# A change to a kernel

A Trainium2 kernel in raw Bass. Each change is traced through the code before it is run; then its result is given, and at the end why.

## The inputs

From the reference program:

~~~python
D_MODEL = 1024
BATCH = 1
SEQ = 256
DEPTH = 2
CTX_LEN = 256
GRID_W = 64
N_EVEN = (DEPTH + 1) // 2
N_ODD = DEPTH // 2
EPS = 1e-6
MLA_HEADS = 8
QK_NOPE = 64
QK_ROPE = 32
QK_HEAD = QK_NOPE + QK_ROPE
V_HEAD = 64
Q_LORA = 256
KV_LORA = 128
MLA_WIDTH = MLA_HEADS * V_HEAD
ROPE_BASE = 10000.0
ATTN_BLOCK = 128
S5_WIDTH = 512
S5_GROUP = 16
S5_GROUPS = S5_WIDTH // S5_GROUP
S5_STATE = 64
S5_MIN_STEP = 1e-3
S5_MAX_STEP = 1e-1
EVEN_IN = Q_LORA + KV_LORA + QK_ROPE + S5_WIDTH
EVEN_OUT = MLA_WIDTH + S5_WIDTH
HY_WIDTH = D_MODEL
FILT_EMB = 33
FILT_BANDS = (FILT_EMB - 1) // 2
FILT_HIDDEN = 64
SHORT_CONV = 3
HY_MIN_DECAY = -math.log(1e-2) / 1.5
HY_MAX_DECAY = -math.log(1e-2) / 0.3
N_EXPERTS = 64
TOP_K = 6
EXPERT_FF = 256
SHARED_FF = 256
ROUTE_SCALE = 2.5
MOE_BLOCK = 256
kernel_name = 'hybrid_mla_s5_hyena_moe_prefix_dit'
~~~

The reference program's inputs, by name, type and shape:

~~~text
x: float32 [1, 256, 1024]
c: float32 [1, 1024]
ctx: float32 [1, 256, 1024]
c_ctx: float32 [1024]
ada_w: float32 [2, 1024, 6144]
ada_b: float32 [2, 6144]
ev_w_in: float32 [1, 1024, 928]
mla_q_norm: float32 [1, 256]
mla_w_uq: float32 [1, 256, 768]
mla_kv_norm: float32 [1, 128]
mla_w_ukv: float32 [1, 128, 1024]
mla_q_qknorm: float32 [1, 96]
mla_k_qknorm: float32 [1, 96]
s5_lam_re: float32 [1, 2, 32, 64]
s5_lam_im: float32 [1, 2, 32, 64]
s5_log_step: float32 [1, 2, 32]
s5_b_re: float32 [1, 2, 32, 64, 16]
s5_b_im: float32 [1, 2, 32, 64, 16]
s5_c_re: float32 [1, 2, 32, 16, 64]
s5_c_im: float32 [1, 2, 32, 16, 64]
s5_d: float32 [1, 512]
s5_glu_w: float32 [1, 512, 512]
s5_glu_b: float32 [1, 512]
ev_w_out: float32 [1, 1024, 1024]
hy_w_in: float32 [1, 1024, 3072]
hy_conv_w: float32 [1, 3, 3072]
hy_conv_b: float32 [1, 3072]
hy_f_w1: float32 [1, 33, 64]
hy_f_b1: float32 [1, 64]
hy_f_w2: float32 [1, 64, 64]
hy_f_b2: float32 [1, 64]
hy_f_w3: float32 [1, 64, 2048]
hy_f_freq: float32 [1, 64]
hy_bias: float32 [1, 1024]
hy_w_out: float32 [1, 1024, 1024]
moe_router_w: float32 [2, 1024, 64]
moe_router_b: float32 [2, 64]
moe_w_gate: float32 [2, 64, 1024, 256]
moe_w_up: float32 [2, 64, 1024, 256]
moe_w_down: float32 [2, 64, 256, 1024]
moe_sh_gate: float32 [2, 1024, 256]
moe_sh_up: float32 [2, 1024, 256]
moe_sh_down: float32 [2, 256, 1024]
~~~

## The kernel

This version passes the check below. Parts that the changes do not touch are left out, as marked.

~~~python
import math
from contextlib import ExitStack
import numpy as np
import concourse.bass as bass
from concourse import mybir
F32 = mybir.dt.float32
U32 = mybir.dt.uint32
BF16 = mybir.dt.bfloat16
ALU = mybir.AluOpType
ACT = mybir.ActivationFunctionType
AX = mybir.AxisListType
P = 128
D = 1024
KD = D // P
L = 256
EPS = 1e-6
HEADS, NOPE, ROPE, VH = 8, 64, 32, 64
QKH = NOPE + ROPE
QL, KVL = 256, 128
G5, C5, N5 = 32, 16, 64
T5 = 8
NCH = 2 * L // T5
XCH = L // T5
NT5 = G5
GP = G5 // 2
TW = T5 * C5
# ... lines 27 to 31 left out
FH, FE = 64, 33
RING = 6
# ... lines 34 to 40 stand in the diff
GU, HT, DN, ACC = 0, 1, 2, 4
OV_SEL, OV_INDEX, OV_TURNED, OV_HIDDEN, OV_HIDDEN_TURNED, OV_ROWS, OVD = 2, 8, 10, 11, 12, 13, 13
# ... lines 43 to 45 left out
ADC = 512
NADC = 2 * 6 * D // ADC
# ... lines 48 to 53 left out
    out, at = {}, 0
    for name, width in widths:
# ... lines 56 to 58 left out
COLS, NCOLS = offsets((("ada_b", 2 * 48 * 2), ("c", KD * 2), ("qn", 2), ("kvn", 1), ("qqk", 1), ("kqk", 1),
# ... lines 60 to 63 left out
CST, NCST = offsets((("ident", P), ("cos", L), ("sin", L), ("swap", QKH), ("eye16", C5), ("pick", 2 * HEADS - 1), ("fold", 2 * 10)))
# ... lines 65 to 68 left out
        self.eng, self.own, self.sem, self.n, self.counts = eng, semaphore, sem, 0, {}
# ... lines 70 to 73 left out
    def then(self, ins, name):
        self.counts[name] = self.counts.get(name, 0) + 1
        ins.then_inc(self.sem(name), 1)
        self.eng.wait_ge(self.sem(name), self.counts[name])
def program(nc, A):
    with ExitStack() as ctx:
        sems = {}
        def sem(name):
            if name not in sems:
                sems[name] = ctx.enter_context(nc.semaphore(name))
            return sems[name]
        NAR = 53120
        ar = ctx.enter_context(nc.sbuf_tensor("arena", [P, NAR], F32))
        ps = ctx.enter_context(nc.psum_tensor("ps", [P, 8, 512], F32))
        scr = {n: nc.dram_tensor(n, sh, F32, kind="Internal").ap()
               for n, sh in (("u_scr", [G5 * C5, T5, NCH]), ("k_scr", [2 * C5, GP, 15 * C5]),
                             ("h_scr", [L, D]))}
# ... lines 91 to 96 left out
        def at(a, width, rows=P):
            return ar[0:rows, a:a + width]
        r_cst, r_cols, r_x, r_h = region(NCST), region(NCOLS), region(KD * L), region(2 * KD * L)
        r_mod, r_ones, r_row, r_sc = region(192), region(P), region(1024), region(16)
        r_eps, r_st, r_flag, r_pad = region(1), region(34), region(2), region(3)
        r_free = top[0]
        ident = at(r_cst, P)
        ones = at(r_ones, P)
        def cst(name, rows=P):
            a, w = CST[name]
            return at(r_cst + a, w, rows)
        def col(name, i=0, n=1, rows=P):
            return at(r_cols + COLS[name][0] + i, n, rows)
        def tiles(a, k, n, rows=P):
            return at(a, k * n, rows).rearrange("p (k t) -> p k t", k=k)
# ... lines 112 to 119 left out
        rkq = at(r_row, 3 * L, HEADS)
        rsx = at(r_row, 512)
        stx = at(r_row + 512, 512)
        ra, rb, rc, rd = region(8192), region(9216), region(4096), region(4096)
        re, rh, rf, rg = region(2048), region(NS5P), region(4096), region(2560)
        ri, rj, rk, rl = region(89 * NT5), region(512), region(2048), region(35 * 64)
# ... lines 126 to 132 stand in the diff
        vt = tiles(ra + 6144, 4, 512)
        w_out = tiles(ra, KD, D)
        bm = at(rb, 4096).rearrange("p (b t r m) -> p b t r m", b=2, t=8, r=2)
# ... lines 136 to 141 left out
        bt = at(rd, 4096).rearrange("p (b r t m) -> p b r t m", b=2, r=2, t=8)
        turn_tmp = tiles(rk, HEADS, L, QKH)
        kk = at(rg, 4 * 240).rearrange("p (i j c) -> p i j c", j=15, c=C5)
        toep = tiles(rd, G5, TW)
        bdr = at(re, NT5 * 32).rearrange("p (t m) -> p t m", m=32)
        bdi = at(re + NT5 * 32, NT5 * 32).rearrange("p (t m) -> p t m", m=32)
# ... lines 148 to 160 left out
        fb_tmp = at(rl + 128, 512).rearrange("p (t c) -> p t c", c=C5)
        sql = tiles(rl + 640, 2, 512)
        sqh = tiles(rl + 640, 3, 512, QKH)
# ... lines 164 to 168 left out
        def s5(name):
            a, w = S5P[name]
            v = at(rh + a, w)
            return v if w == NT5 else v.rearrange("p (t c) -> p t c", c=C5)
        def sm(i, n=1):
            return at(ri + NT5 * i, NT5 * n)
        pw = at(ri + NT5 * 30, 18 * NT5).rearrange("p (r j t) -> p r j t", r=2, j=9)
        fb = at(ri + NT5 * 48, 2 * NT5 * C5).rearrange("p (r t c) -> p r t c", r=2, c=C5)
# ... lines 177 to 261 left out
        def ada_chunk(pe, i):
            c = (i - FIRST) % GROUP
            if i == FIRST + GROUP:
                pe.wait_ge(sem("modc_ready"), 1)
            for half in range(2):
# ... lines 267 to 273 stand in the diff
            pe.wait_ge(sem("adrow_ready"), 2 + n)
            for j in range(4):
                last = pe.matmul(ps[:, 7, 2 * GROUP * j:2 * GROUP * (j + 1)], adline[:, j * P:(j + 1) * P], cst("fold"), start=True, stop=True)
            last.then_inc(sem("ada_turned"), 1)
        def ada_evict(act, f, ch, n):
            act.wait_ge(sem("ada_mm"), FIRST + GROUP * (n + 1))
            ch.then(f(adline, ps[:, 7, :], ACT.Copy), "adrow_ready")
        def ada_copy(act, f, ch, n):
            act.wait_ge(sem("ada_turned"), 2 + n)
            c0 = 4 * (FIRST + GROUP * n)
            ch.then(f(modc[:, c0:c0 + 4 * GROUP].rearrange("p (c j) m -> p j c m", j=4),
                      ps[:, 7, 0:8 * GROUP].rearrange("p (j c m) -> p j c m", j=4, m=2), ACT.Copy), "modc_ready")
# ... lines 286 to 291 left out
        def attend_out(dve, ch, h):
            dve.wait_ge(sem("pv_mm"), h + 1)
            rows = slice((h % 2) * VH, (h % 2 + 1) * VH)
# ... lines 295 to 297 left out
        def _(sp):
# ... lines 299 to 312 stand in the diff
            load(at(rh, NS5P), A["s5p"], "s5p_in")
            load(cx, A["ctxT"], "ctx_in")
            for i in range(FIRST):
                load(ada_first[i], A["ada_w"][i], f"ada_c{i}")
            load(w_in[:, :, 0:UOFF], A["w_in"][:, :, 0:UOFF], "win_in")
# ... lines 318 to 349 stand in the diff
                load(at(rtb, NE), A["router_b"][li:li + 1].broadcast_to([P, NE]), "rw_in")
                load(at(r_mc, NMCST), A["mcst"], "rw_in")
# ... lines 352 to 354 left out
                sp.wait_ge(sem("hrow_ready"), 4 * (li + 1))
                load(scr["h_scr"].rearrange("(t p) n -> p t n", p=P), xg[:, 0:2], "hscr_out")
                sp.wait_ge(sem("idx_ready"), 2 * li + 2)
                load(wring[:, 4], A["w_experts"][li, 4], "w_slot4")
                sp.wait_ge(sem("sh_down"), li + 1)
                load(wring[:, 5], A["w_experts"][li, 5], "w_slot5")
                for e in range(RING, NE):
                    sp.wait_ge(sem("dn_mm"), li * NP + (e - RING) // 2 + 1)
                    load(wring[:, slot_of(e)], A["w_experts"][li, e], f"w_slot{slot_of(e)}")
                sp.wait_ge(sem("dn_mm"), (li + 1) * NP)
                def more(s, i):
                    sp.wait_ge(sem(f"ov_d{li}"), i * OVD + OVD * NE * (s - 1) + 1)
                    sp.dma_start(wring[:, 0], A["w_experts"][li, i]).then_inc(sem(f"ov_w{li}"), 16)
                overflow(li, sp, more)
            moe_loads(0)
            sp.wait_ge(sem("moe_x"), 1)
            for i in range(6):
                if i >= 3:
                    sp.wait_ge(sem("hy_proj"), i - 2)
# ... lines 374 to 379 left out
            sp.wait_ge(sem("hy_proj"), 6)
            load(hyo, A["hy_w_out"], "hyo_in")
            moe_loads(1)
            sp.wait_ge(sem("moe_x"), 2)
            load(A["out"], xT, "out_done")
            sp.wait_ge(sem("out_done"), 16)
        @block.gpsimd
        def _(pool):
# ... lines 388 to 394 left out
            pool.wait_ge(sem("proj_mm"), 7)
# ... lines 396 to 407 left out
            pool.wait_ge(sem("est_ready"), 8)
# ... lines 409 to 412 left out
            for out in (est[:, 0:8], tree[:, 0:4], est[:, 0:2], st[:, 2:3]):
# ... lines 414 to 420 left out
                src = out
# ... lines 422 to 427 left out
            def moe_pool(li):
# ... lines 429 to 442 left out
                def more(s, i):
                    pool.wait_ge(sem(f"ov_d{li}"), i * OVD + OVD * NE * (s - 1) + OV_INDEX)
                    pool.wait_ge(sem(f"ov_t{li}"), i + NE * (s - 1) + 1)
                    pool.tensor_tensor(ov_pad, ones[:, 0:1], ones[:, 0:1], ALU.add).then_inc(sem(f"ov_t{li}"), 1)
# ... lines 447 to 452 left out
        def _(pe):
            def mm(out, lhsT, rhs, start, stop, skip=False):
                return pe.matmul(out, lhsT, rhs, start=start, stop=stop, skip_group_check=skip)
            def sum_squares(src, bank, n):
                for k in range(KD):
# ... lines 458 to 467 stand in the diff
                        j0 = 0 if d == 0 else 1
                        off = (2 * i + d) * TW
                        for b, tab in ((bdr, ctr), (bdi, ctn)):
                            for q in range(4):
                                g = 8 * half + 4 * i + q
# ... lines 473 to 488 stand in the diff
            pe.wait_ge(sem("squared"), 2)
            sum_squares(hT, 0, 512).then_inc(sem("norm_mm"), 1)
            pe.wait_ge(sem("cleared"), 3)
            for i in range(FIRST):
# ... lines 493 to 497 left out
                last.then_inc(sem("ada_mm"), 1)
# ... lines 499 to 503 left out
            for bank, c0, m in ((0, QL, P), (1, QL + KVL - NOPE, QKH)):
                for k in range(KD):
                    if bank == 0:
                        pe.wait_ge(sem("h_ctx"), k + 1)
# ... lines 508 to 534 stand in the diff
                for k in range(2):
                    last = mm(ps[0:QKH, 3 + h // 2, (h % 2) * L:(h % 2 + 1) * L], w_uq[:, k, h * QKH:(h + 1) * QKH], ql[:, k], k == 0, k == 1)
                if h % 2:
                    last.then_inc(sem("head_mm"), 1)
            pe.wait_ge(sem("kvl_normed"), 1)
            pe.wait_ge(sem("bm_evicted"), 8)
            for h in range(HEADS):
# ... lines 542 to 621 stand in the diff
                    pe.wait_ge(sem("exp_done"), n - 2)
                mm(ps[:, score_bank[n % 3], :], qh[:, h, t * P:(t + 1) * P], kh[:, h], True, True).then_inc(sem("scores_done"), 1)
# ... lines 624 to 631 left out
            def s5_outputs(j):
                if j == 0:
                    pe.wait_ge(sem("scan_done"), 2)
                    pe.wait_ge(sem("toep_in"), 16 * 2 * T5)
# ... lines 636 to 640 left out
                for g0 in (4 * j, 4 * j + 2):
                    for g in (g0, g0 + 1):
                        mm(out_of(g), U[:, g, XCH:2 * XCH], toep[:, g], True, False)
                    for d in range(2):
                        j0 = 1 - d
                        for r, tab in ((0, ctr), (1, ctn)):
                            for g in (g0, g0 + 1):
                                rows = slice((g % 2) * N5, (g % 2 + 1) * N5)
# ... lines 649 to 654 left out
            for n in range(2 * HEADS):
# ... lines 656 to 660 left out
                for k in range(4):
                    last = pe.transpose(ps[:, 2 + n % 2, k * P:(k + 1) * P], prob[:, n % 3, k * P:(k + 1) * P], ident)
                last.then_inc(sem("pT_mm"), 1)
# ... lines 664 to 699 stand in the diff
                    last = mm(ps[:, j // 2, (j % 2) * L:(j % 2 + 1) * L], w_out[:, k, j * P:(j + 1) * P], zT[:, k - 4], False, k == KD - 1, skip=True)
                last.then_inc(sem("mix_mm"), 1)
            def moe_pe(li):
                def turn(out, in_, one, first):
                    return mm(out, in_, one, True, True) if first else pe.transpose(out, in_, one)
                def gate_up_half(n, k0):
                    for k in range(k0, k0 + 4):
                        for g in range(2):
                            rows = slice(g * S, (g + 1) * S)
# ... lines 709 to 721 left out
                sum_squares(sqX, 4, L).then_inc(sem("norm_mm"), 1)
# ... lines 723 to 758 left out
                mm(ps[:, 0, 2 * NE:3 * NE], ones, m1_, False, True).then_inc(sem("pos_mm"), 1)
# ... lines 760 to 843 left out
            sum_squares(sqX, 6, L).then_inc(sem("norm_mm"), 1)
# ... lines 845 to 911 left out
        def _(act):
            ch = Chain(act, sem("act_chain"), sem)
            def f(out, in_, func, **kw):
                return act.activation(out, in_, func, **kw)
            act.wait_ge(sem("small_in"), 32)
            act.wait_ge(sem("cleared"), 1)
            ch.then(f(scz[:, :, 2 * GROUP - 2:2 * GROUP], col("c", 0, 16).rearrange("p (k m) -> p k m", m=2), ACT.Silu), "sc_ready")
            def rms(bank, n, count, name, rows=P, width=D, out=None):
                act.wait_ge(sem(name), count)
                return f(out if out is not None else stx[:, 0:n], ps[0:rows, bank, 0:n], ACT.Sqrt, scale=1.0 / width, bias=at(r_eps, 1, rows))
# ... lines 922 to 931 left out
            act.wait_ge(sem("cleared"), 1)
            ch.then(rms(0, 512, 1, "norm_mm", out=rs0), "rms_ready")
            act.wait_ge(sem("ada_mm"), FIRST)
            ch.then(f(adrow, ps[:, 4, :], ACT.Copy), "adrow_ready")
            act.wait_ge(sem("first_mod"), 1)
            for k in range(KD):
                f(hT[:, k, L:2 * L], hT[:, k, L:2 * L], ACT.Identity, scale=scol(0, 1, k), bias=scol(0, 0, k)).then_inc(sem("h_x"), 1)
            act.wait_ge(sem("proj_mm"), 1)
            ch.then(f(kvl, ps[:, 0, :], ACT.Copy), "kvl_evicted")
            act.wait_ge(sem("proj_mm"), 2)
            ch.then(f(krl, ps[0:QKH, 1, :], ACT.Copy), "kvl_evicted")
            act.wait_ge(sem("proj_mm"), 3)
            ch.then(f(ql.rearrange("p k t -> p (k t)"), ps[:, 2, :], ACT.Copy), "kvl_evicted")
            ch.then(f(sql[:, 0], ql.rearrange("p k t -> p (k t)"), ACT.Square), "squared")
            ch.then(f(sql[:, 1], kvl, ACT.Square), "squared")
# ... lines 947 to 1004 stand in the diff
                act.wait_ge(sem("max_done"), n + 1)
                if n >= 3:
                    act.wait_ge(sem("pT_mm"), n - 2)
# ... lines 1008 to 1029 stand in the diff
                ch.then(rms(4, L, 4 + 2 * li, "norm_mm"), "rms_ready")
                act.wait_ge(sem("logits"), li + 1)
# ... lines 1032 to 1037 left out
                def turned_rows(n):
                    act.wait_ge(sem("tx_mm"), li * NP + n + 1)
                    f(xgT[:, n % 2, 0:4].rearrange("p k t -> p (k t)"), ps[:, DN, :], ACT.Copy).then_inc(sem("xt_act"), 1)
                turned_rows(0)
                for n in range(NP):
# ... lines 1043 to 1049 left out
                    f(yb[:, 0, 512:], ps[:, DN + 1, :], ACT.Copy).then_inc(sem("y_act"), 1)
                    act.wait_ge(sem("y_dve"), 2 * (li * NP + n) + 1)
                    f(yb[:, 1], yr, ACT.Copy).then_inc(sem("y_act"), 1)
# ... lines 1053 to 1088 left out
        def _(dve):
            ch = Chain(dve, sem("dve_chain"), sem)
            tt, ts, stt = dve.tensor_tensor, dve.tensor_scalar, dve.scalar_tensor_tensor
            M, AD, SU = ALU.mult, ALU.add, ALU.subtract
            ch(dve.memset(at(r_eps, 1), EPS))
            ch.then(dve.memset(at(rz, KD * (4 * GROUP - 2)), 0.0), "cleared")
            ch(dve.memset(bdr.rearrange("p t m -> p (t m)"), 0.0))
            ch(dve.memset(bdi.rearrange("p t m -> p (t m)"), 0.0))
            dve.memset(ps[:, 4, :], 0.0).then_inc(sem("cleared"), 1)
            dve.wait_ge(sem("small_in"), 32)
            dve.tensor_reduce(cst("fold"), ident.rearrange("p (g m) -> p m g", m=32)[:, 0:2 * GROUP], AX.X, ALU.add).then_inc(sem("cleared"), 1)
            dve.wait_ge(sem("s5_step"), 1)
            def cmul(o, a, b, t):
                ch(tt(t, a[1], b[1], M))
                ch(tt(o[0], a[0], b[0], M))
                ch(tt(o[0], o[0], t, SU))
                ch(tt(t, a[1], b[0], M))
                ch(tt(o[1], a[0], b[1], M))
                ch(tt(o[1], o[1], t, AD))
# ... lines 1108 to 1140 left out
            ch(dve.tensor_copy(B8[:, 1], pw[:, 1, 8]))
            dve.wait_ge(sem("rms_ready"), 1)
# ... lines 1143 to 1164 stand in the diff
            ch.then(ts(mod[:, 0, 1], mod[:, 0, 1], 1.0, None, AD), "first_mod")
            rms_n = [3]
            def inv_rms(n):
                rms_n[0] += 1
                dve.wait_ge(sem("rms_ready"), rms_n[0])
# ... lines 1170 to 1173 left out
            def modulated(dst, li, m, jsh):
                for k in range(KD):
# ... lines 1176 to 1181 stand in the diff
                for d in range(2):
                    gs = slice(4 * q, 4 * q + 4)
                    def B(r):
                        return fb[:, r].rearrange("p (g d) c -> p g d c", d=2)[:, gs, d].unsqueeze(2).broadcast_to([P, 4, T5, C5])
                    def W(r):
                        v = pw[:, r, 0:8].rearrange("p j (g d) -> p g d j", d=2)[:, gs, d]
                        v = v[:, :, ::-1] if d == 0 else v
                        return v.unsqueeze(3).broadcast_to([P, 4, T5, C5])
                    o = [bt[:, q % 2, r].rearrange("p (g d) (j c) -> p g d j c", d=2, c=C5)[:, :, d] for r in range(2)]
                    ch(tt(bt_tmp, B(1), W(1), M))
                    ch(tt(o[0], B(0), W(0), M))
                    ch(tt(o[0], o[0], bt_tmp, SU))
                    ch(tt(bt_tmp, B(1), W(0), M))
                    ch(tt(o[1], B(0), W(1), M))
                    ins = tt(o[1], o[1], bt_tmp, AD)
                    ch(ins) if d == 0 else ch.then(ins, "bt_ready")
# ... lines 1198 to 1226 left out
            dve.wait_ge(sem("rms_ready"), 2)
# ... lines 1228 to 1230 left out
            dve.wait_ge(sem("rms_ready"), 3)
            ch(dve.reciprocal(stx, stx))
            ch.then(stt(kvl, kvl, col("kvn"), stx, M, M), "kvl_normed")
# ... lines 1234 to 1263 stand in the diff
                ch(tt(t1, a, state, M))
# ... lines 1265 to 1280 stand in the diff
                    ch(dve.tensor_reduce(at(r_st + 32, 1), ps[:, score_bank[n % 3], :], AX.X, ALU.max))
                    ch.then(ts(at(r_st + n, 1), at(r_st + 32, 1), -QKH ** -0.5, None, M), "max_done")
# ... lines 1283 to 1522 left out
    cos, sin = np.ones((QKH, L), np.float32), np.zeros((QKH, L), np.float32)
    cos[NOPE:] = np.repeat(np.cos(ang), 2, 0)
    sin[NOPE:] = np.repeat(np.sin(ang), 2, 0)
    swap = np.zeros((QKH, QKH), np.float32)
# ... lines 1527 to 1535 left out
def hyena_constants():
# ... lines 1537 to 1542 left out
    C, S = np.cos(w).astype(np.float32), np.sin(w).astype(np.float32)
# ... lines 1544 to 1566 left out
    def put(name, v, rows=P):
# ... lines 1568 to 1621 left out
    A = {k[3:]: nc.dram_tensor(k, v.shape, mybir.dt.from_np(v.dtype), kind="ExternalInput").ap() for k, v in arrays.items()}
# ... lines 1623 to 1627 left out
~~~

## The check

Each version is built for the chip and then run in the instruction-level simulator with its race detector on. The run must end, and the outputs must be finite and agree with the reference within bounds. A version can fail by a data race, a semaphore race, a deadlock, NaN or inf, wrong values, a read of memory that it has not written, or a refusal by the build. The simulator fills memory that was never written with NaN and refuses most reads of bytes that still belong to an earlier tile.

## Change 1, to the kernel above

~~~diff
--- before.py
+++ after.py
@@ -34,7 +34,7 @@
 S = 64
 NP = NE // 2
 FIRST, GROUP = 4, 10
-FILL_AT, OUT_AT = 10, 18
+SECOND, THIRD, FILL_AT, OUT_AT = 9, 12, 15, 21
 CTAB_STEPS, ODD_AT = 24, 9
 SG = 8
 GD = 3
@@ -126,7 +126,9 @@
         rz = region(KD * (4 * GROUP - 2))
         scz = tiles(rz, KD, 4 * GROUP - 2)
         ada_first = [tiles(a, KD, ADC) for a in (rb, rb + 4096, rc, rd)]
-        ada_half = at(re, 4096).rearrange("p (h k n) -> p h k n", h=2, k=4)
+        def ada_half(i, half):
+            a = rb if i < SECOND else r_h if i < THIRD else re
+            return tiles(a + half * 4 * ADC, 4, ADC)
         w_in = tiles(ra, KD, EVIN)
         kh = tiles(ra, HEADS, 2 * L, QKH)
         qh = tiles(ra + 4096, HEADS, L, QKH)
@@ -267,7 +269,7 @@
                 pe.wait_ge(sem(f"ada_in{half}"), 16 * (i - FIRST + 1))
                 for k in range(4):
                     a = 2 * (GROUP - 1 - c)
-                    last = pe.matmul(ps[32 * k:32 * k + 2 * GROUP, 7, :], scz[:, 4 * half + k, a:a + 2 * GROUP], ada_half[:, half, k],
+                    last = pe.matmul(ps[32 * k:32 * k + 2 * GROUP, 7, :], scz[:, 4 * half + k, a:a + 2 * GROUP], ada_half(i, half)[:, k],
                                      start=c == 0 and half == 0, stop=c == GROUP - 1 and half == 1, skip_group_check=True)
                 last.then_inc(sem("ada_used" if half == 0 else "ada_mm"), 1)
         def ada_turn(pe, n):
@@ -299,14 +301,16 @@
             def load(dst, src, name, n=16):
                 sp.dma_start(dst, src).then_inc(sem(name), 16)
             def ada_load(i):
+                if i == FIRST:
+                    sp.wait_ge(sem("ada_mm"), 1)
+                elif i == SECOND:
+                    sp.wait_ge(sem("proj_mm"), 7)
+                elif i == THIRD:
+                    sp.wait_ge(sem("kk_mm"), 2)
                 for half in range(2):
-                    if i == FIRST:
-                        sp.wait_ge(sem("kk_mm"), 2)
-                    elif half == 0:
-                        sp.wait_ge(sem("ada_used"), i - FIRST)
-                    else:
-                        sp.wait_ge(sem("ada_mm"), i)
-                    load(ada_half[:, half], A["ada_w"][i][:, 4 * half:4 * half + 4], f"ada_in{half}")
+                    if i > FIRST:
+                        sp.wait_ge(sem("ada_used" if half == 0 else "ada_mm"), i - FIRST if half == 0 else i)
+                    load(ada_half(i, half), A["ada_w"][i][:, 4 * half:4 * half + 4], f"ada_in{half}")
             load(at(r_cols, NCOLS), A["cols"], "small_in")
             load(at(r_cst, NCST), A["cst"], "small_in")
             load(xT, A["xT"], "x_in")
@@ -318,32 +322,32 @@
             load(w_in[:, :, UOFF:], A["w_in"][:, :, UOFF:], "uw_in")
             load(w_uq, A["w_uq"], "uw_in")
             load(w_ukv, A["w_ukv"], "uw_in")
+            for i in range(FIRST, SECOND):
+                ada_load(i)
             sp.wait_ge(sem("u_evicted"), 4)
             load(scr["u_scr"].rearrange("(i p) t c -> p i (t c)", p=P), u_sb.rearrange("p i t c -> p i (t c)"), "uscr_out")
             sp.wait_ge(sem("uscr_out"), 16)
             sp.wait_ge(sem("ctab_ready"), 1)
             for t in range(T5):
                 load(U[t * C5:(t + 1) * C5], scr["u_scr"][:, t].rearrange("(g p) c -> p g c", p=C5), "U_in")
-            ada_load(4)
+            for i in range(SECOND, THIRD):
+                ada_load(i)
             sp.wait_ge(sem("kk_ready"), 1)
             for q in range(4):
                 load(scr["k_scr"].rearrange("r (i q) n -> r i q n", q=4)[:, :, q], kk[32 * q:32 * q + 32].rearrange("p i j c -> p i (j c)"), "kscr_out")
-            ada_load(5)
-            ada_load(6)
-            for i in range(7, OUT_AT + 3):
+            for i in range(THIRD, FILL_AT):
                 ada_load(i)
-                if FILL_AT <= i < FILL_AT + 4:
-                    sp.wait_ge(sem("kscr_out"), 64)
-                    sp.wait_ge(sem("bt_turned"), 16)
-                    for t in (2 * (i - FILL_AT), 2 * (i - FILL_AT) + 1):
-                        for g2 in range(2):
-                            load(toep[t * C5:(t + 1) * C5].rearrange("p (g b) m -> p g b m", b=2)[:, :, g2],
-                                 scr["k_scr"][g2 * C5:(g2 + 1) * C5, :, (T5 - 1 - t) * C5:(2 * T5 - 1 - t) * C5], "toep_in")
+            sp.wait_ge(sem("kscr_out"), 64)
+            sp.wait_ge(sem("bt_turned"), 16)
+            for t in range(T5):
+                for g2 in range(2):
+                    load(toep[t * C5:(t + 1) * C5].rearrange("p (g b) m -> p g b m", b=2)[:, :, g2],
+                         scr["k_scr"][g2 * C5:(g2 + 1) * C5, :, (T5 - 1 - t) * C5:(2 * T5 - 1 - t) * C5], "toep_in")
+            for i in range(FILL_AT, NADC):
+                ada_load(i)
             sp.wait_ge(sem("pv_mm"), HEADS)
             load(w_out, A["ev_w_out"], "wout_in")
             load(glu_w, A["glu_w"], "glu_in")
-            for i in range(OUT_AT + 3, NADC):
-                ada_load(i)
             def moe_loads(li):
                 sp.wait_ge(sem("x_mixed"), li + 1)
                 load(rw, A["router_w"][li], "rw_in")
@@ -458,10 +462,9 @@
                     last = mm(ps[:, bank, 0:n], ones, src[:, k], k == 0, k == KD - 1)
                 return last
             def chunk_kernels(half):
-                bank = (7, 1)[half]
+                bank = (2, 1)[half]
                 if half == 0:
                     pe.wait_ge(sem("ctab_ready"), 1)
-                else:
                     pe.wait_ge(sem("kh_evicted"), HEADS)
                 for i in range(2):
                     for d in range(2):
@@ -473,16 +476,16 @@
                                 last = mm(ps[32 * q:32 * q + 32, bank, off:off + TW], b[:, 2 * g + d],
                                           tab[:, g, d, j0:j0 + T5].rearrange("p j c -> p (j c)"), b is bdr, b is bdi)
                 last.then_inc(sem("kk_mm"), 1)
-            def b_matrices(q):
+            def b_piece(n):
+                q, r, hb = n // 4, n // 2 % 2, n % 2
+                if n >= 8:
+                    pe.wait_ge(sem("bm_evicted"), n)
+                elif n >= 2:
+                    pe.wait_ge(sem("bm_evicted"), n - 1)
                 pe.wait_ge(sem("bt_ready"), q + 1)
-                for r in range(2):
-                    for hb in range(2):
-                        n = 4 * q + 2 * r + hb
-                        if n >= 2:
-                            pe.wait_ge(sem("bm_evicted"), n - 1)
-                        for t in range(4):
-                            last = pe.transpose(ps[:, 2 * (n % 2), t * P:(t + 1) * P], bt[:, q % 2, r, hb * 4 + t], ident)
-                        last.then_inc(sem("bt_turned"), 1)
+                for t in range(4):
+                    last = pe.transpose(ps[:, 3 if n >= 8 else 2 * (n % 2), t * P:(t + 1) * P], bt[:, q % 2, r, hb * 4 + t], ident)
+                last.then_inc(sem("bt_turned"), 1)
             pe.wait_ge(sem("sc_ready"), 1)
             pe.wait_ge(sem("small_in"), 32)
             pe.wait_ge(sem("ones_ready"), 1)
@@ -508,27 +511,34 @@
                         pe.wait_ge(sem("h_x"), k + 1)
                     last = mm(ps[0:m, bank, :], w_in[:, k, c0:c0 + m], hT[:, k], k == 0, k == KD - 1)
                 last.then_inc(sem("proj_mm"), 1)
+                ada_chunk(pe, FIRST + bank)
             for i in range(2):
                 for k in range(KD):
                     last = mm(ps[:, 2, i * L:(i + 1) * L], w_in[:, k, i * P:(i + 1) * P], hT[:, k, L:2 * L], k == 0, k == KD - 1)
             last.then_inc(sem("proj_mm"), 1)
+            ada_chunk(pe, FIRST + 2)
             def proj_u(i):
                 for k in range(KD):
                     last = mm(ps[:, 3 + i, :], w_in[:, k, UOFF + i * P:UOFF + (i + 1) * P], hT[:, k], k == 0, k == KD - 1)
                 last.then_inc(sem("proj_mm"), 1)
             pe.wait_ge(sem("uw_in"), 48)
             proj_u(0)
+            ada_chunk(pe, FIRST + 3)
             proj_u(1)
+            ada_chunk(pe, FIRST + 4)
             pe.wait_ge(sem("squared"), 3)
+            pe.wait_ge(sem("u_evicted"), 1)
             for i in range(2):
-                last = mm(ps[:, 7, 0:L], ones, sql[:, 0, i * L:(i + 1) * L], i == 0, i == 1)
+                last = mm(ps[:, 3, 0:L], ones, sql[:, 0, i * L:(i + 1) * L], i == 0, i == 1)
             last.then_inc(sem("norm_mm"), 1)
             pe.wait_ge(sem("squared"), 4)
             mm(ps[:, 1, :], ones, sql[:, 1], True, True).then_inc(sem("norm_mm"), 1)
-            b_matrices(0)
+            for n in range(4):
+                b_piece(n)
             proj_u(2)
             proj_u(3)
-            b_matrices(1)
+            for n in range(4, 8):
+                b_piece(n)
             pe.wait_ge(sem("ql_normed"), 1)
             pe.wait_ge(sem("u_evicted"), 4)
             for h in range(HEADS):
@@ -542,80 +552,90 @@
                 if h >= 3:
                     pe.wait_ge(sem("kh_evicted"), h - 2)
                 mm(ps[0:NOPE, h % 3, :], w_ukv[:, h * P:h * P + NOPE], kvl, True, True).then_inc(sem("head_mm"), 1)
+            ada_chunk(pe, SECOND)
+            def pick(h):
+                return at(r_cst + CST["pick"][0] + HEADS - 1 - h, HEADS, QKH)
+            pe.wait_ge(sem("kh_evicted"), HEADS - 1)
+            for h in range(HEADS):
+                if h % 2 == 0:
+                    pe.wait_ge(sem("sq_head"), h // 2 + 1)
+                last = mm(ps[0:HEADS, 0, 0:L], pick(h), sqh[:, h // 2 % 3, (h % 2) * L:(h % 2 + 1) * L], h == 0, h == HEADS - 1)
+                if h % 2:
+                    last.then_inc(sem("rot_mm"), 1)
             for t in range(4):
                 pe.wait_ge(sem("qh_evicted"), t + 1)
                 mm(ps[:, 3 + t, :], kvl[:, t * P:(t + 1) * P],
                    w_ukv.rearrange("p (h n) -> p h n", h=HEADS)[:, :, NOPE:P], True, True).then_inc(sem("head_mm"), 1)
+            ada_chunk(pe, SECOND + 1)
             chunk_kernels(0)
             chunk_kernels(1)
-            def pick(h):
-                return at(r_cst + CST["pick"][0] + HEADS - 1 - h, HEADS, QKH)
+            ada_chunk(pe, SECOND + 2)
             pe.wait_ge(sem("vt_evicted"), 4)
             for h in range(HEADS):
-                if h % 2 == 0:
-                    pe.wait_ge(sem("sq_head"), h // 2 + 1)
-                last = mm(ps[0:HEADS, 5, 0:L], pick(h), sqh[:, h // 2 % 3, (h % 2) * L:(h % 2 + 1) * L], h == 0, h == HEADS - 1)
-                if h % 2:
-                    last.then_inc(sem("rot_mm"), 1)
-            for h in range(HEADS):
                 pe.wait_ge(sem("sq_head"), 4 + h + 1)
-                mm(ps[0:HEADS, 6, :], pick(h), sqh[:, (4 + h) % 3], h == 0, h == HEADS - 1).then_inc(sem("rot_mm"), 1)
+                mm(ps[0:HEADS, 3, :], pick(h), sqh[:, (4 + h) % 3], h == 0, h == HEADS - 1).then_inc(sem("rot_mm"), 1)
+            def over_features(o, h, a, n):
+                return mm(o, ident[0:HEADS, h:h + 1].broadcast_to([HEADS, QKH]), rkq[:, a:a + n], True, True)
+            turning = (4, 5, 6, 0)
+            pe.wait_ge(sem("qh_normed"), 1)
+            for b in range(4):
+                for h in (2 * b, 2 * b + 1):
+                    last = over_features(ps[0:QKH, turning[b], (h % 2) * L:(h % 2 + 1) * L], h, 2 * L, L)
+                last.then_inc(sem("rot_mm"), 1)
+            ada_chunk(pe, THIRD)
             def estimates(b):
-                if b >= 4:
-                    pe.wait_ge(sem("est_ready"), b - 3)
+                if b >= 2:
+                    pe.wait_ge(sem("est_ready"), b - 1)
                 q, r = b // 2, b % 2
                 for t in range(8):
                     for g2 in range(2):
-                        last = mm(ps[g2 * N5:(g2 + 1) * N5, 3 + b % 4, t * NCH:(t + 1) * NCH], bm[:, q % 2, t, r, g2 * N5:(g2 + 1) * N5],
+                        last = mm(ps[g2 * N5:(g2 + 1) * N5, 1 + b % 2, t * NCH:(t + 1) * NCH], bm[:, q % 2, t, r, g2 * N5:(g2 + 1) * N5],
                                   U[:, 2 * ((8 * q + t) // 2) + g2], True, True)
                 last.then_inc(sem("head_mm"), 1)
+            def spread_keys(h):
+                if h < 4:
+                    pe.wait_ge(sem("rope_done"), h + 1)
+                else:
+                    pe.wait_ge(sem("kh_normed"), 1 + h - 3)
+                over_features(ps[0:QKH, turning[h % 4], :], h, 0, 2 * L).then_inc(sem("rot_mm"), 1)
             pe.wait_ge(sem("kk_ready"), 1)
-            ada_chunk(pe, 4)
             pe.wait_ge(sem("U_in"), 16 * T5)
-            pe.wait_ge(sem("qrms"), 2)
             estimates(0)
             estimates(1)
-            b_matrices(2)
+            pe.wait_ge(sem("qrms"), 2)
+            b_piece(8)
             estimates(2)
+            b_piece(9)
             estimates(3)
-            ada_chunk(pe, 5)
-            b_matrices(3)
-            pe.wait_ge(sem("bm_evicted"), 12)
+            b_piece(10)
+            pe.wait_ge(sem("qh_normed"), 1 + 4)
+            for b in range(4):
+                mm(ps[0:QKH, turning[b], :], cst("swap", QKH), qh[:, 2 * b:2 * b + 2].rearrange("p h t -> p (h t)"), True, True).then_inc(sem("rot_mm"), 1)
+            b_piece(11)
+            ada_chunk(pe, THIRD + 1)
+            pe.wait_ge(sem("kh_normed"), 1)
+            spread_keys(0)
+            spread_keys(1)
+            b_piece(12)
+            spread_keys(2)
+            spread_keys(3)
+            b_piece(13)
             estimates(4)
+            b_piece(14)
             estimates(5)
-            ada_chunk(pe, 6)
+            b_piece(15)
+            ada_turn(pe, 0)
+            for h in range(4, HEADS):
+                spread_keys(h)
+            ada_chunk(pe, THIRD + 2)
             pe.wait_ge(sem("bm_evicted"), 16)
             estimates(6)
             estimates(7)
-            def over_features(o, h, a, n):
-                return mm(o, ident[0:HEADS, h:h + 1].broadcast_to([HEADS, QKH]), rkq[:, a:a + n], True, True)
-            pe.wait_ge(sem("qh_normed"), 1)
-            pe.wait_ge(sem("kk_ready"), 1)
-            for b in range(4):
-                if b == 3:
-                    pe.wait_ge(sem("qh_normed"), 1 + 1)
-                for h in (2 * b, 2 * b + 1):
-                    last = over_features(ps[0:QKH, b % 3, (h % 2) * L:(h % 2 + 1) * L], h, 2 * L, L)
-                last.then_inc(sem("rot_mm"), 1)
-            pe.wait_ge(sem("kh_normed"), 1)
-            pe.wait_ge(sem("est_ready"), 8)
-            for h in range(HEADS):
-                if h >= 4:
-                    pe.wait_ge(sem("kh_normed"), 1 + h - 3)
-                over_features(ps[0:QKH, 3 + h % 4, :], h, 0, 2 * L).then_inc(sem("rot_mm"), 1)
-                if h == 3:
-                    ada_chunk(pe, 7)
-            pe.wait_ge(sem("qh_normed"), 1 + 4)
             pe.wait_ge(sem("kh_normed"), 1 + HEADS)
             for b in range(4):
-                mm(ps[0:QKH, b, :], cst("swap", QKH), qh[:, 2 * b:2 * b + 2].rearrange("p h t -> p (h t)"), True, True).then_inc(sem("rot_mm"), 1)
-            ada_chunk(pe, 8)
-            for b in range(4):
-                if b == 3:
-                    pe.wait_ge(sem("rope_done"), 1)
-                mm(ps[0:QKH, (4, 5, 6, 0)[b], :], cst("swap", QKH), kh[:, 2 * b:2 * b + 2, L:2 * L], True, True).then_inc(sem("rot_mm"), 1)
-            ada_chunk(pe, 9)
+                mm(ps[0:QKH, turning[b], :], cst("swap", QKH), kh[:, 2 * b:2 * b + 2, L:2 * L], True, True).then_inc(sem("rot_mm"), 1)
             pe.wait_ge(sem("rope_done"), 10)
+            pe.wait_ge(sem("est_ready"), 8)
             def scores(n):
                 h, t = n // 2, n % 2
                 if n >= 3:
@@ -664,36 +684,32 @@
                 if n % 2 == 0:
                     if n >= 2:
                         attend(n // 2 - 1)
-                    if FILL_AT - 1 + n // 2 == FIRST + GROUP - 1:
-                        ada_turn(pe, 0)
-                else:
+                elif FILL_AT + n // 2 < OUT_AT:
                     ada_chunk(pe, FILL_AT + n // 2)
             attend(HEADS - 1)
             pe.wait_ge(sem("pT_ready"), 2 * HEADS)
             pe.wait_ge(sem("att_ready"), HEADS)
             for j in range(G5 // 4):
                 s5_outputs(j)
-                if j % 2:
+                if j % 2 and j < G5 // 4 - 1:
                     ada_chunk(pe, OUT_AT + j // 2)
+            ada_turn(pe, 1)
             pe.wait_ge(sem("y_evicted"), 8)
             for i in range(4):
                 for t in range(T5):
                     last = pe.transpose(ps[:, 5 + i // 2, (i % 2) * L + t * XCH:(i % 2) * L + (t + 1) * XCH],
                                         ys[:, i, t].rearrange("p g c -> p (g c)"), ident[0:XCH, 0:XCH])
             last.then_inc(sem("yT_mm"), 1)
-            ada_chunk(pe, NADC - 2)
             pe.wait_ge(sem("wout_in"), 16)
             for j in range(KD):
                 for k in range(4):
                     mm(ps[:, j // 2, (j % 2) * L:(j % 2 + 1) * L], w_out[:, k, j * P:(j + 1) * P], att[:, k], j % 2 == 0 and k == 0, False, skip=True)
-            ada_chunk(pe, NADC - 1)
             pe.wait_ge(sem("z_ready"), 2)
             pe.wait_ge(sem("glu_in"), 16)
             for j in range(4):
                 for k in range(4):
                     last = mm(ps[:, 5 + j // 2, (j % 2) * L:(j % 2 + 1) * L], glu_w[:, k, j * P:(j + 1) * P], zT[:, k], k == 0, k == 3)
                 last.then_inc(sem("glu_mm"), 1)
-            ada_turn(pe, 1)
             pe.wait_ge(sem("s5_out"), 4)
             for j in range(KD):
                 for k in range(4, KD):
@@ -947,58 +963,71 @@
             def u_evict(i):
                 act.wait_ge(sem("proj_mm"), 4 + i)
                 ch.then(f(u_sb[:, i], ps[:, 3 + i, :].rearrange("p (c t) -> p t c", t=T5), ACT.Copy), "u_evicted")
-            def b_evict(q):
+            def b_evict(n):
+                q, r, hb = n // 4, n // 2 % 2, n % 2
                 if q >= 2:
                     act.wait_ge(sem("head_mm"), 16 + 2 * (q - 2) + 2)
-                for n in range(4 * q, 4 * q + 4):
-                    act.wait_ge(sem("bt_turned"), n + 1)
-                    r, hb = n // 2 % 2, n % 2
-                    ch.then(f(bm[:, q % 2, 4 * hb:4 * hb + 4, r], ps[:, 2 * (n % 2), :].rearrange("p (t m) -> p t m", t=4), ACT.Copy), "bm_evicted")
+                act.wait_ge(sem("bt_turned"), n + 1)
+                ch.then(f(bm[:, q % 2, 4 * hb:4 * hb + 4, r], ps[:, 3 if n >= 8 else 2 * (n % 2), :].rearrange("p (t m) -> p t m", t=4), ACT.Copy), "bm_evicted")
             u_evict(0)
             u_evict(1)
-            ch.then(rms(7, L, 2, "norm_mm", width=QL, out=rsx[:, 0:L]), "rms_ready")
+            ch.then(rms(3, L, 2, "norm_mm", width=QL, out=rsx[:, 0:L]), "rms_ready")
             ch.then(rms(1, 512, 3, "norm_mm", width=KVL), "rms_ready")
-            b_evict(0)
+            for n in range(4):
+                b_evict(n)
             u_evict(2)
             u_evict(3)
-            b_evict(1)
-            for b in range(4):
-                act.wait_ge(sem("head_mm"), b + 1)
-                ch.then(f(qh[:, 2 * b:2 * b + 2].rearrange("p h t -> p (h t)"), ps[0:QKH, 3 + b, :], ACT.Copy), "qh_evicted")
-            for t in range(4):
-                act.wait_ge(sem("head_mm"), 12 + t + 1)
-                ch.then(f(vt[:, t], ps[:, 3 + t, :], ACT.Copy), "vt_evicted")
+            for n in range(4, 8):
+                b_evict(n)
             def square_head(n):
                 if n >= 3:
                     act.wait_ge(sem("rot_mm"), n - 2)
                 src = qh[:, 2 * n:2 * n + 2].rearrange("p h t -> p (h t)") if n < 4 else kh[:, n - 4]
                 ch.then(f(sqh[:, n % 3], src, ACT.Square), "sq_head")
-            for n in range(4):
-                square_head(n)
+            for b in range(4):
+                act.wait_ge(sem("head_mm"), b + 1)
+                ch.then(f(qh[:, 2 * b:2 * b + 2].rearrange("p h t -> p (h t)"), ps[0:QKH, 3 + b, :], ACT.Copy), "qh_evicted")
+                if b < 3:
+                    square_head(b)
+            for h in range(HEADS):
+                act.wait_ge(sem("head_mm"), 4 + h + 1)
+                ch.then(f(kh[0:NOPE, h], ps[0:NOPE, h % 3, :], ACT.Copy), "kh_evicted")
+            square_head(3)
+            act.wait_ge(sem("rot_mm"), 4)
+            ch.then(f(rkq[:, 2 * L:3 * L], ps[0:HEADS, 0, 0:L], ACT.Sqrt, scale=1.0 / QKH, bias=at(r_eps, 1, HEADS)), "qrms")
+            for t in range(4):
+                act.wait_ge(sem("head_mm"), 12 + t + 1)
+                ch.then(f(vt[:, t], ps[:, 3 + t, :], ACT.Copy), "vt_evicted")
             act.wait_ge(sem("kr_copied"), 1)
             for n in range(HEADS):
-                act.wait_ge(sem("kh_evicted"), n + 1)
                 square_head(4 + n)
-            act.wait_ge(sem("rot_mm"), 4)
-            ch.then(f(rkq[:, 2 * L:3 * L], ps[0:HEADS, 5, 0:L], ACT.Sqrt, scale=1.0 / QKH, bias=at(r_eps, 1, HEADS)), "qrms")
             act.wait_ge(sem("rot_mm"), 12)
-            ch.then(f(rkq[:, 0:2 * L], ps[0:HEADS, 6, :], ACT.Sqrt, scale=1.0 / QKH, bias=at(r_eps, 1, HEADS)), "qrms")
+            ch.then(f(rkq[:, 0:2 * L], ps[0:HEADS, 3, :], ACT.Sqrt, scale=1.0 / QKH, bias=at(r_eps, 1, HEADS)), "qrms")
             def est_evict(b):
                 act.wait_ge(sem("head_mm"), 16 + b + 1)
                 r, g0 = b % 2, (b // 2) * 8
-                src = ps[:, 3 + b % 4, :].rearrange("p (g d c) -> p g d c", d=2, c=NCH)
+                src = ps[:, 1 + b % 2, :].rearrange("p (g d c) -> p g d c", d=2, c=NCH)
                 dst = est[:, :, r, g0:g0 + 8].rearrange("p s (g d) -> p g d s", d=2)
                 ch(f(dst[:, :, 0], src[:, :, 0], ACT.Copy))
                 ch(f(dst[:, :, 1, 0:XCH], src[:, :, 1, XCH - 1::-1], ACT.Copy))
                 ch.then(f(dst[:, :, 1, XCH:NCH], src[:, :, 1, NCH - 1:XCH - 1:-1], ACT.Copy), "est_ready")
             est_evict(0)
             est_evict(1)
-            b_evict(2)
+            b_evict(8)
             est_evict(2)
+            b_evict(9)
             est_evict(3)
-            b_evict(3)
+            b_evict(10)
+            b_evict(11)
+            b_evict(12)
+            act.wait_ge(sem("uscr_out"), 16)
+            ada_evict(act, f, ch, 0)
+            b_evict(13)
             est_evict(4)
+            b_evict(14)
             est_evict(5)
+            b_evict(15)
+            ada_copy(act, f, ch, 0)
             est_evict(6)
             est_evict(7)
             for n in range(2 * HEADS):
@@ -1008,22 +1037,17 @@
                 ch.then(f(prob[:, n % 3], ps[:, score_bank[n % 3], :], ACT.Exp, scale=QKH ** -0.5, bias=at(r_st + n, 1), accum_out=at(r_st + 16 + n, 1)), "exp_done")
                 if n >= 1:
                     turned(act, f, ch, n - 1)
-                if n == 2 * (GROUP + FIRST - FILL_AT):
-                    act.wait_ge(sem("uscr_out"), 16)
-                    ada_evict(act, f, ch, 0)
-                if n == 2 * (GROUP + FIRST - FILL_AT) + 1:
-                    ada_copy(act, f, ch, 0)
             turned(act, f, ch, 2 * HEADS - 1)
+            ada_evict(act, f, ch, 1)
+            ada_copy(act, f, ch, 1)
             act.wait_ge(sem("yT_mm"), 1)
             for b in range(2):
                 ins = f(zT[:, 2 * b:2 * b + 2].rearrange("p i (c t) -> p i t c", t=T5),
                         ps[:, 5 + b, :].rearrange("p (i t c) -> p i t c", i=2, t=T5), ACT.Gelu_apprx_tanh)
                 ch.then(ins, "z_ready")
-            ada_evict(act, f, ch, 1)
             for j in range(4):
                 act.wait_ge(sem("glu_mm"), j // 2 * 2 + 2)
                 ch.then(f(yT.rearrange("p i t c -> p i (t c)")[:, j], ps[:, 5 + j // 2, (j % 2) * L:(j % 2 + 1) * L], ACT.Sigmoid, bias=col("glub", j)), "glu_sig")
-            ada_copy(act, f, ch, 1)
             def moe_act(li):
                 act.wait_ge(sem("x_mixed"), li + 1)
                 ch.then(f(sqX, xT, ACT.Square), "squared")
@@ -1143,22 +1167,6 @@
             ch(dve.reciprocal(rs0, rs0))
             for v, src, r in ((hT[:, :, 0:L], cx, rs0[:, 0:L]), (hT[:, :, L:2 * L], xT, rs0[:, L:2 * L])):
                 ch(tt(v, src, r.unsqueeze(1).broadcast_to([P, KD, L]), M))
-            ch(tt(sm(15), sm(7), sm(7), M))
-            ch(tt(sm(16), s5("lim"), s5("lim"), M))
-            ch(tt(sm(15), sm(15), sm(16), AD))
-            ch(dve.reciprocal(sm(16), sm(15)))
-            ch(ts(sm(17), pw[:, 0, 1], -1.0, None, AD))
-            ch(tt(sm(18), sm(7), sm(16), M))
-            ch(tt(sm(19), s5("lim"), sm(16), M))
-            ch(ts(sm(19), sm(19), -1.0, None, M))
-            cmul((sm(20), sm(21)), (sm(17), pw[:, 1, 1]), (sm(18), sm(19)), sm(22))
-            def over(v):
-                return v.rearrange("p (t c) -> p t c", c=1).broadcast_to([P, NT5, C5])
-            cmul((fb[:, 0], fb[:, 1]), (s5("br"), s5("bi")), (over(sm(20)), over(sm(21))), fb_tmp)
-            for g2 in range(2):
-                rows = slice(g2 * N5, (g2 + 1) * N5)
-                ch(dve.tensor_copy(bdr[rows, :, g2 * C5:(g2 + 1) * C5], fb[rows, 0]))
-                ch(dve.tensor_copy(bdi[rows, :, g2 * C5:(g2 + 1) * C5], fb[rows, 1]))
             dve.wait_ge(sem("ada_turned"), 1)
             ch(tt(modc[:, 0:16].rearrange("p (c j) m -> p j c m", j=4), ps[:, 3, 0:32].rearrange("p (j c m) -> p j c m", j=4, m=2),
                   col("ada_b", 0, 32).rearrange("p (c j m) -> p j c m", j=4, m=2), AD))
@@ -1176,6 +1184,22 @@
                     ch(ts(dst[:, k], dst[:, k], scol(li, jsh + 1, k, m), scol(li, jsh, k, m), M, AD))
             for k in range(KD):
                 ts(hT[:, k, 0:L], hT[:, k, 0:L], scol(0, 1, k, 1), scol(0, 0, k, 1), M, AD).then_inc(sem("h_ctx"), 1)
+            ch(tt(sm(15), sm(7), sm(7), M))
+            ch(tt(sm(16), s5("lim"), s5("lim"), M))
+            ch(tt(sm(15), sm(15), sm(16), AD))
+            ch(dve.reciprocal(sm(16), sm(15)))
+            ch(ts(sm(17), pw[:, 0, 1], -1.0, None, AD))
+            ch(tt(sm(18), sm(7), sm(16), M))
+            ch(tt(sm(19), s5("lim"), sm(16), M))
+            ch(ts(sm(19), sm(19), -1.0, None, M))
+            cmul((sm(20), sm(21)), (sm(17), pw[:, 1, 1]), (sm(18), sm(19)), sm(22))
+            def over(v):
+                return v.rearrange("p (t c) -> p t c", c=1).broadcast_to([P, NT5, C5])
+            cmul((fb[:, 0], fb[:, 1]), (s5("br"), s5("bi")), (over(sm(20)), over(sm(21))), fb_tmp)
+            for g2 in range(2):
+                rows = slice(g2 * N5, (g2 + 1) * N5)
+                ch(dve.tensor_copy(bdr[rows, :, g2 * C5:(g2 + 1) * C5], fb[rows, 0]))
+                ch(dve.tensor_copy(bdi[rows, :, g2 * C5:(g2 + 1) * C5], fb[rows, 1]))
             def b_tables(q):
                 if q >= 2:
                     dve.wait_ge(sem("bt_turned"), 4 * (q - 1))
@@ -1234,30 +1258,40 @@
             for i in range(16, CTAB_STEPS):
                 chunk_table(i)
             b_tables(2)
-            for h in range(HEADS):
-                dve.wait_ge(sem("head_mm"), 4 + h + 1)
-                ch.then(dve.tensor_copy(kh[0:NOPE, h], ps[0:NOPE, h % 3, :]), "kh_evicted")
+            b_tables(3)
             ch(tt(td, col("s5d", 0, GP, 32).rearrange("p (i q) -> p i q", q=4).unsqueeze(3).broadcast_to([32, 4, 4, C5]),
                   cst("eye16", 32).unsqueeze(1).unsqueeze(1).broadcast_to([32, 4, 4, C5]), M))
             for q in range(4):
                 ch(dve.tensor_copy(td4[32 * q:32 * q + 32], td[:, :, q]))
+            dve.wait_ge(sem("qrms"), 1)
+            ch.then(dve.reciprocal(rkq[:, 2 * L:3 * L], rkq[:, 2 * L:3 * L]), "qh_normed")
             for half in range(2):
                 dve.wait_ge(sem("kk_mm"), half + 1)
-                src = ps[:, (7, 1)[half], :].rearrange("p (i d j c) -> p i d j c", d=2, j=T5, c=C5)
+                src = ps[:, (2, 1)[half], :].rearrange("p (i d j c) -> p i d j c", d=2, j=T5, c=C5)
                 gs = slice(2 * half, 2 * half + 2)
                 ch(dve.tensor_copy(kk[:, gs, 0:8], src[:, :, 1]))
                 ch(tt(kk[:, gs, 7], kk[:, gs, 7], src[:, :, 0, 0], AD))
                 ch(dve.tensor_copy(kk[:, gs, 8:15], src[:, :, 0, 1:8]))
             ch.then(tt(kk[:, :, 7], kk[:, :, 7], td4, AD), "kk_ready")
-            b_tables(3)
-            dve.wait_ge(sem("qrms"), 1)
-            ch.then(dve.reciprocal(rkq[:, 2 * L:3 * L], rkq[:, 2 * L:3 * L]), "qh_normed")
-            dve.wait_ge(sem("qrms"), 2)
-            ch.then(dve.reciprocal(rkq[:, 0:2 * L], rkq[:, 0:2 * L]), "kh_normed")
+            turning = (4, 5, 6, 0)
             for b in range(4):
                 dve.wait_ge(sem("rot_mm"), 12 + b + 1)
                 v = qh[:, 2 * b:2 * b + 2].rearrange("p h t -> p (h t)")
-                ch.then(stt(v, v, col("qqk", rows=QKH), ps[0:QKH, b % 3, :], M, M), "qh_normed")
+                ch.then(stt(v, v, col("qqk", rows=QKH), ps[0:QKH, turning[b], :], M, M), "qh_normed")
+            dve.wait_ge(sem("qrms"), 2)
+            ch.then(dve.reciprocal(rkq[:, 0:2 * L], rkq[:, 0:2 * L]), "kh_normed")
+            def rope(first, v):
+                for b in range(4):
+                    dve.wait_ge(sem("rot_mm"), first + b + 1)
+                    ch.then(tt(turn_tmp[:, 2 * b:2 * b + 2], ps[0:QKH, turning[b], :].rearrange("p (h t) -> p h t", h=2),
+                               cst("sin", QKH).unsqueeze(1).broadcast_to([QKH, 2, L]), M), "rope_done")
+                ch(tt(v, v, cst("cos", QKH).unsqueeze(1).broadcast_to([QKH, HEADS, L]), M))
+                ch.then(tt(v, v, turn_tmp, AD), "rope_done")
+            rope(16, qh)
+            for h in range(HEADS):
+                dve.wait_ge(sem("rot_mm"), 20 + h + 1)
+                ch.then(stt(kh[:, h], kh[:, h], col("kqk", rows=QKH), ps[0:QKH, turning[h % 4], :], M, M), "kh_normed")
+            rope(28, kh[:, :, L:2 * L])
             def pair_step(out, state, flipped, add, n):
                 t1, t2 = wide[:, 0:n], out
                 a, b = (v.unsqueeze(1).broadcast_to([P, n, 2, NT5]) for v in (A8, B8))
@@ -1265,16 +1299,6 @@
                 ch(tt(t1, t1, add, AD))
                 ch(tt(t2, b, flipped, M))
                 return tt(out, t2, t1, AD)
-            for h in range(HEADS):
-                dve.wait_ge(sem("rot_mm"), 16 + h + 1)
-                ch.then(stt(kh[:, h], kh[:, h], col("kqk", rows=QKH), ps[0:QKH, 3 + h % 4, :], M, M), "kh_normed")
-            for first, banks, v in ((24, (0, 1, 2, 3), qh), (28, (4, 5, 6, 0), kh[:, :, L:2 * L])):
-                for b in range(4):
-                    dve.wait_ge(sem("rot_mm"), first + b + 1)
-                    ch.then(tt(turn_tmp[:, 2 * b:2 * b + 2], ps[0:QKH, banks[b], :].rearrange("p (h t) -> p h t", h=2),
-                               cst("sin", QKH).unsqueeze(1).broadcast_to([QKH, 2, L]), M), "rope_done")
-                ch(tt(v, v, cst("cos", QKH).unsqueeze(1).broadcast_to([QKH, HEADS, L]), M))
-                ch.then(tt(v, v, turn_tmp, AD), "rope_done")
             for n in range(2 * HEADS + 1):
                 if n < 2 * HEADS:
                     dve.wait_ge(sem("scores_done"), n + 1)
~~~

### Trace

1. Hunks in order.
 - Constants: SECOND 9, THIRD 12, FILL_AT 15, OUT_AT 21.
 - `ada_half(i, half)`: buffers at rb, r_h, re; `ada_chunk` reads it.
 - SP: chunk loads regrouped, toep loads in one block, `w_out` and `glu_w` after all chunks.
 - PE: `chunk_kernels` bank 7 to 2; `b_piece` with bank 3 from n=8; chunks 4 to 8 among projections; ql norm in bank 3; q squares in bank 0, key squares in bank 3; estimates in banks 1 and 2; rotations in banks 4, 5, 6, 0; turns moved.
 - ACT: per-piece `b_evict`, kh evictions, earlier squares, earlier `ada_evict`/`ada_copy`.
 - DVE: S5 input coefficients later, `b_tables(3)` earlier, q rope before key scaling.

2. Chunk census. NADC = 24. PE issues 4, 5 in the bank loop, 6, 7, 8, then 9, 10, 11, then 12, 13, 14, then 15 to 20 (odd n, n//2 = 0..5), then 21, 22, 23 (j = 1, 3, 5). Each occurs once. SP loads ranges 4..8, 9..11, 12..14, 15..23. For i=5 SP waits `ada_used` 1 and `ada_mm` 5; for i=14, 10 and 14; for i=23, 19 and 23. These are exactly the previous chunk's releases, so one DMA per half semaphore is in flight and the 16-count waits are unambiguous.

3. Do the three buffers hit live data? The rb buffer spans rb..rb+4096, which is `ada_first[0]`, read by first chunk 0; `sp.wait_ge(sem("ada_mm"), 1)` covers that. `bm` has the same bytes, but ACT writes it only after `bt_turned` 1, and `b_piece(0)` follows chunk 8 in PE program order. The Trainium skill (TensorE page) states matmuls complete in program order. The r_h buffer is hT's 4096 words; `proj_mm` 7 follows the last `proj_u`. The re buffer is the old location, with the old `kk_mm` 2 guard protecting `bdr`, `bdi`. Names placed in r_h by omitted lines cannot be checked.

4. Bank 7 now accumulates from the projections on. Projections use 0 to 6, ql norm moved to 3, kernels to 2. Chunk 4 has start in four separate 32-partition quadrants; the turn reuses the bank after `adrow_ready` 2, and chunk 14 waits `modc_ready` 1. No printed user remains between.

5. Early PE banks. Norm into bank 3 waits `u_evicted` 1. `proj_u(2)` and `proj_u(3)` write 5 and 6. q heads rewrite bank 3 only after `ql_normed`, downstream of ACT's read. `b_piece` 0 and 1 use banks 0 and 2, whose evictions precede `squared` 4 on ACT. Pieces 2 to 7 wait n-1 evictions, matching two alternating banks. No overlap.

6. kh and q squares. kh banks are h%3 with `kh_evicted` h-2. `bm_evicted` 8 precedes them. The square sum in bank 0 waits `kh_evicted` 7, so h=6, bank 0's last user, is out; h=7 is in bank 1. ACT evicts all eight kh, then `square_head(3)` waits `rot_mm` 1. Could this cycle? PE pair 0 needs only `kh_evicted` 7 and `sq_head` 1, both earlier on ACT, plus chunk 9. Chunk 9's load waits `ctab_ready`; the printed DVE order has `chunk_table(16..23)` ahead of anything needing later PE work. No cycle appears.

7. Squares in `sqh` start while DVE may be in chunk tables. `sqh` is rl+640..2176. The first two slots cover the `sql` bytes, whose PE reads precede `head_mm` 1. `fb_tmp` ends at rl+640. Where chunk-table scratch sits is left out. rkq columns 512..767 share `stx`, but the q sqrt follows `rot_mm` 4, behind `kvl_normed`. Columns 0..511 share `rsx`, read before `ql_normed`. Closed for the printed names.

8. Kernels. `chunk_kernels(0)` waits `kh_evicted` 8, freeing banks 2 and 1. Moved DVE writes of `bdr` and `bdi` still precede `ctab_ready`. `b_tables(3)` waits `bt_turned` 8, met by pieces 4 to 7 before q heads. SP's chunk 11 load needs chunk 10, before the kernels; chunk 12 needs `kk_ready` on SP, and DVE reaches it with `qrms` 1 and `kk_mm` 2, both earlier. No cycle.

9. Rotation counts: q squares 1..4, key squares 5..12, q spread 13..16, q swap 17..20, key spread 21..28, key swap 29..32. DVE waits 12+b+1, `rope(16)`, 20+h+1, `rope(28)`: equal. Bank 0's first spread waits `qh_normed` 1, after ACT's sqrt read it; banks 4, 5, 6 wait `vt_evicted` 4. Key spread h<4 waits `rope_done` h+1, when q's sine product has left that bank. h=4 waits `kh_normed` 2, the reciprocal plus head 0. Key swap waits 9. Scores wait 10 = two ropes of five. Exact.

10. Estimates and pieces. Est b waits `est_ready` b-1, two banks. First use follows `kk_ready`, so DVE has read banks 2 and 1. Piece 8 in bank 3 follows `qrms` 2; each piece n≥8 waits n evictions, one bank. ACT order est0, est1, b8, est2, b9, est3, b10, b11, b12, ada_evict, b13, est4, b14, est5, b15, ada_copy, est6, est7. PE gives est0, est1, p8, est2, p9, est3, p10, q swap, p11, chunk 13, key spreads, p12, spreads, p13, est4, p14, est5, p15, turn. Every ACT wait is issued before PE blocks on its result. `bm` half 0 is rewritten after `head_mm` 18 and half 1 after 20; estimates 4 follow `bm_evicted` 13, estimates 6 follow 16.

11. `ada_evict(0)` needs `ada_mm` 14, after chunk 13, before p12. It writes `adline` much earlier, alongside DVE's `turn_tmp` at rk. Is `adline` disjoint from rk? It apparently shares u_sb bytes, given the `uscr_out` wait, but both definitions are left out. The same applies to `ada_evict(1)`, which now overlaps the `ys` writes. Nothing printed makes either a collision.

12. kh changes writer to ACT. DVE's later scaling reads it through ACT square, PE sum, ACT sqrt and `qrms` 2, an ordered path; the pool's rope rows join through `kr_copied` before ACT's key squares. Partitions 0..63 and the rope rows stay disjoint.

13. Tail. toep loads wait `kscr_out` 64 and `bt_turned` 16, and post 16 DMAs, equal to `16 * 2 * T5`. `ada_evict(1)` waits 24 = all chunks; `ada_turn(1)` waits `adrow_ready` 3. Chunk 23's load needs chunk 22 in the S5 loop, without needing `w_out`; `w_out` then waits `pv_mm` 8. Nothing cycles.

14. Weighing: counts, banks and orders agree throughout. The riskiest new access is `adline` written during rope, whose placement is unseen. The riskiest printed one, rb under `bm`, closes by `act.wait_ge(sem("bt_turned"), n + 1)` after chunk 8. A pass is expected, with a data race through a hidden alias the leading alternative.

Verdict before the run: it passes the check (chance of passing: 70 in 100).

### Result

The version read memory that it had not written, or went out of bounds.

~~~text
RuntimeError: Attempt to read data for psum tensor ps (id: 1) accessed memory that's partially uninitialized
~~~

## Trying a fix

The message names the PSUM tensor `ps` and a read that meets some unwritten bytes; it gives no bank. `ada_evict` copies all of `ps[:, 7, :]`, but `ada_chunk` writes only `ps[32 * k:32 * k + 2 * GROUP, 7, :]`, 20 of each 32 partitions. Rows 20 to 31 of each quadrant were formerly filled by `chunk_kernels(0)`, whose four `q` matmuls cover 128 partitions and whose offsets cover 512 columns. The line `bank = (2, 1)[half]` took that writer away, and the ql norm left for bank 3, so no printed instruction fills those rows before `ada_evict(act, f, ch, 0)`. With the eviction kept as it is, a repair must put finite values there before chunk 4, since the fold matmul reads all rows of `adline`. Moving the kernels back would overwrite the running sums. The existing clear of bank 4 shows the place: bank 7 needs the same, before `cleared` reaches 3.

~~~diff
--- before.py
+++ after.py
@@ -1119,4 +1119,5 @@
             ch(dve.memset(bdr.rearrange("p t m -> p (t m)"), 0.0))
             ch(dve.memset(bdi.rearrange("p t m -> p (t m)"), 0.0))
+            ch(dve.memset(ps[:, 7, :], 0.0))
             dve.memset(ps[:, 4, :], 0.0).then_inc(sem("cleared"), 1)
             dve.wait_ge(sem("small_in"), 32)
~~~

The new memset writes every byte of bank 7 and is chained before the second and third increments of `cleared`. PE waits for `cleared` 3 before the first chunks, hence before chunk 4, so the order is closed and no count changes. The `start` matmuls overwrite rows 0 to 19; the others stay zero for the fold. The remaining risk is a hidden second fault: `adline` during the rope, or left-out names under the buffer at `r_h`. A pass remains likelier. Chance of passing: 75 in 100.

The patched version passed the check.

The run confirms that clearing bank 7 removes the refused read and that no second fault stops the check; the patched version was not run on a chip. The patch cures the fault and keeps the whole change. It adds one more DVE step ahead of `cleared` 2 and 3. Two sentences of the try are too strong. The rows need finite values before the first eviction, not before chunk 4; before chunk 4 is a place where a clear of the whole bank cannot destroy running sums. The other rows also stay zero only up to `ada_turn(pe, 0)`, which writes columns 0 to 79 of bank 7 on all 128 partitions. The second eviction therefore reads its results there in rows 20 to 31 of each quadrant, which are written bytes, and zeros in the remaining columns. That `ch` orders the memset rests on left-out lines of `Chain`. The clear could equally stand before the memset of `bdr`.

## Why change 1 failed

The deciding rule is the check's own: a PSUM read must cover written bytes only. The older kernel was protected by a side effect of the kernels' old bank. The Trainium skill (PSUM page) says that matmuls leave the data on inactive partitions of a quadrant untouched, so the new zeros last until the first eviction.

On a chip, stale rows meet zero rows of `fold`, since its reduction takes only the first 20 columns of each group, so finite leftovers cancel. The same page says that data persists between kernels. A leftover NaN or inf could spoil the product (not run), so harm depends on the previous contents.

The trace in hindsight. Step 4 is where the fault was missed. It noted that "Projections use 0 to 6, ql norm moved to 3, kernels to 2" and closed with "No printed user remains between". That tested bank 7 only for collisions. It assumed the removed users had contributed nothing the eviction needed.

Steps 10, 11 and 13 followed `ada_evict` for waits and its destination, never for the coverage of its source. Step 14's "banks and orders agree throughout" was therefore unsupported, and its leading alternative, a hidden alias, was the wrong kind of fault. No second fault showed in the run, and the patched version keeps the lines that the other steps counted.

To carry over. When a change moves a PSUM user to another bank, list the rows and columns it used to write in the old bank and check that each remaining read there is still covered, above all where matmuls write only part of each 32-partition quadrant.
